# A change to a kernel

A Trainium2 kernel in raw Bass. Each change is traced through the code before it is run; then its result is given, and at the end why.

## The inputs

From the reference program:

~~~python
D_MODEL = 2048
BATCH = 1
SEQ = 512
DEPTH = 1
PLE_DIM = 256
ATT_HEADS = 16
ATT_HD = 64
ATT_W = ATT_HEADS * ATT_HD
ROT_DIM = ATT_HD // 4
ROPE_THETA = 500000.0
DILATION_CFG = ((128, 1), (512, 4), (2048, 16))
HG_HEADS = 8
HG_DK = 128
HG_DV = 128
HG_W = HG_HEADS * HG_DV
HG_F = HG_HEADS * HG_DK
HG_CHUNK = 64
MIX_W = ATT_W + HG_W
SPLITS = (ATT_W, ATT_W, ATT_W, ATT_W,
          HG_F, HG_F, HG_F, HG_W, HG_W)
IN_W = sum(SPLITS)
SPLIT_IDX = [int(i) for i in np.cumsum(SPLITS)[:-1]]
EPS = 1e-6
NEG = -1e30
DEPTH_2 = 2
HEAD_DIM = 128
RET_HEADS = 6
RET_W = RET_HEADS * HEAD_DIM
RET_CHUNK = 128
DIFF_HEADS = 4
DIFF_QK = HEAD_DIM // 2
DIFF_W = DIFF_HEADS * HEAD_DIM
Q_BLOCK = 128
LRU_W = 768
LRU_BLOCKS = 8
LRU_BW = LRU_W // LRU_BLOCKS
CONV_W = 4
LRU_C = 8.0
D_MIX = RET_W + DIFF_W + LRU_W
SPLIT_SIZES = (RET_W, RET_W, RET_W, RET_W,
               DIFF_W, DIFF_W, DIFF_W, DIFF_W,
               LRU_W, LRU_W)
D_IN = sum(SPLIT_SIZES)
def setup_inputs(seed=0):
    out = dict(first_inputs(seed))
    for name, value in second_inputs(seed + 1).items():
        if name != "x":
            out[name + "_2"] = value
    return out
def setup_inputs(seed=0):
    import zlib
    import numpy as np
    out = dict(_drawn_inputs(seed))
    spreads = {}
    factors = {'lb_fwd': 8.0,
     'lb_bwd': 8.0,
     'diff_lambda_k1_2': 2.853,
     'diff_subln_g_2': 3.597,
     'lru_ba_2': 64.0,
     'lru_bx_2': 63.673,
     'lru_conv_b_2': 3.939}
    for name, (base, spread) in spreads.items():
        noise = np.random.default_rng([zlib.crc32(name.encode()), seed]).standard_normal(out[name].shape)
        drawn = base * np.exp(spread * noise) if base else spread * noise
        out[name] = __import__('jax').numpy.asarray(drawn.astype(out[name].dtype))
    for name, factor in factors.items():
        out[name] = (out[name] * factor).astype(out[name].dtype)
    return out
~~~

## The kernel

This version passes the check below. Parts that the changes do not touch are left out, as marked.

~~~python
import math
from contextlib import ExitStack
import numpy as np
import concourse.bass as bass
from concourse import mybir
F32 = mybir.dt.float32
F32R = mybir.dt.float32r
U8 = mybir.dt.uint8
I32 = mybir.dt.int32
ACT = mybir.ActivationFunctionType
ALU = mybir.AluOpType
AX = mybir.AxisListType
P = 128
S = 512
D = 2048
KT = D // P
EPS = 1e-6
NEG = -1e30
ROWS = 36
E_ROW = 16
X_ROW = 14
PRIMED = 1
# ... lines 23 to 27 left out
ATT_W, ATT_HD = 1024, 64
HG_HEADS = 8
PAIRS = 8
LAYERS = 2
RET_HEADS, DIF_HEADS, LRU_TILES = 6, 4, 6
CHUNK_DECAY = [math.exp(128 * math.log1p(-2.0 ** (-5.0 - h))) for h in range(RET_HEADS)]
LRU_BW = 96
T_PP, T_HGG, T_HG, T_ATT, T_OUT, T_PG, T_L2 = 0, 2, 10, 42, 74, 90, 106
R_LX, R_RET, R_DIF, R_LG, R_OUT, PER_LAYER = 0, 6, 30, 46, 52, 68
NT = T_L2 + LAYERS * PER_LAYER
G_PRE, G_POST, G_PLE, G_HG, LBF, LBB = 0, 16, 32, 48, 49, 65
PAR1 = 81
G2_PRE, G2_POST, G2_SUB, CONV_W, CONV_B, BA, BX, LAM = 0, 16, 32, 33, 57, 63, 69, 75
PAR2 = 81
C_INV, C_EPS, C_LAM = 0, 3, 4
CST = 8
# ... lines 44 to 58 left out
class Tile:
    def __init__(self, c, *terms):
        self.c, self.terms = c, terms
    def plus(self, n):
        return Tile(self.c + n, *self.terms)
    def times(self, k, add=0):
        v = self.c * k + add
        for m, i in self.terms:
            v = i * (m * k) + v
        return v
    def pair(self):
        v = self.c // 2
        for m, i in self.terms:
            v = i * (m // 2) + v
        return v
    @property
    def odd(self):
        return self.c % 2
def build(nc, wt, xT, pT, pos1, pos2, par1, par2, dlam, gw, cst, idn, masks, bias, dec, cmask, out):
    ctx = ExitStack()
    with ctx:
        sems = {}
        def sb(name, shape, dt=F32):
            return ctx.enter_context(nc.sbuf_tensor(name, shape, dt))
        def sem(name):
            if name not in sems:
                sems[name] = ctx.enter_context(nc.semaphore(name))
            return sems[name]
# ... lines 87 to 89 left out
        WH = sb("w_high", [P, KT, P], F32R)
        WL = sb("w_low", [P, KT, P], F32R)
        UH = sb("u_high", [P, KT, S], F32R)
        UL = sb("u_low", [P, KT, S], F32R)
        MIX = sb("mixed", [P, KT, S])
        W = sb("work", [P, ROWS, S])
        work_at = nc.sbuf_base - ROWS * S * 4
        XW = nc.alloc_sbuf_tensor_at("next_weights", [P, 16, S], F32R, offset=work_at + E_ROW * S * 4)
        XV = nc.alloc_sbuf_tensor_at("out_weights", [P, 8, S], F32R, offset=work_at + X_ROW * S * 4)
        MSK = sb("level_masks", [P, 8, P], U8)
        ONES = sb("ones", [P, P])
        IDN = sb("identity", [P, P])
        PR1 = sb("params_1", [P, PAR1])
        PR2 = sb("params_2", [P, LAYERS, PAR2])
        LB = sb("lower_bounds", [P, 4, 8])
        DL = sb("lambda_vectors", [P, LAYERS * 4, 64])
        CS = sb("constants", [P, CST])
        SM = sb("small", [P, 64])
# ... lines 108 to 110 left out
        Z = [ctx.enter_context(nc.psum_tensor(f"z{i}", [P, S], F32)) for i in range(2)]
        SC = [ctx.enter_context(nc.psum_tensor(f"scores{i}", [P, S], F32)) for i in range(2)]
        TP = [ctx.enter_context(nc.psum_tensor(f"turned{i}", [P, S], F32)) for i in range(2)]
        OB = ctx.enter_context(nc.psum_tensor("o_bank", [P, S], F32))
        VB = ctx.enter_context(nc.psum_tensor("v_bank", [P, S], F32))
        def row(r, n=1):
            return W[:, r, :] if n == 1 else W[:, r:r + n, :]
# ... lines 118 to 120 left out
        H = 0
        E = E_ROW
        SQ0, SQ1, ACC, RSTD = 32, 33, 34, 35
# ... lines 124 to 142 left out
        GW, XJ, XC = 9, 12, 16
        SPARE = {2: SC[0], 3: SC[1]}
        PG_BANK = {2: SC[0], 3: SC[1]}
        LX_BANK = {2: SC[0], 3: SC[1], 4: TP[0], 5: TP[1]}
        XHI, XLO = (0, 8), (4, 12)
        def four(r, buf=None):
# ... lines 149 to 154 stand in the diff
        ATT_BANKS = [TP[0], TP[1], OB, VB]
        block = ctx.enter_context(nc.Block())
        @block.sync
        def _(sp):
            def load(t):
                sp.dma_start(RAW[:, t.odd, :], wt[t.times(1)]).then_inc(sem("w_raw1" if t.odd else "w_raw0"), 16)
# ... lines 161 to 168 left out
            with sp.Fori(1, NT // 2) as g:
                for o in range(2):
                    t = Tile(o, (2, g))
                    sp.wait_ge(sem("l_ready"), t.times(4, -4))
# ... lines 173 to 188 left out
                        WH[:, 4 * q:4 * q + 4, :].bitcast(F32), ALU.subtract).then_inc(sem("l_ready"), 1)
# ... lines 190 to 194 left out
                        four(XHI[x] + q, buf).bitcast(F32), ALU.subtract).then_inc(sem("l_ready"), 1)
            def add_residual(tiles):
                pool.wait_ge(sem("x0_loaded"), 16)
                pool.wait_ge(sem("h_loaded"), LAYERS * 64 + 64)
# ... lines 199 to 202 left out
                        pool.tensor_tensor(W[:, m, :], W[:, m, :], MIX[:, m, :], ALU.add).then_inc(sem("h_new"), 1)
# ... lines 204 to 226 left out
        def _(pe):
            def quarter(t, q, gen=None, spare=None, behind=2):
                bank = Z[t.odd] if spare is None else spare
                if q == 0 and spare is None:
                    if t.c in (T_HGG, T_HGG + 1) and not t.terms:
                        pe.wait_ge(sem("e_out"), 16)
                    else:
                        pe.wait_ge(sem("z_free"), t.times(1, 1 - T_HGG - behind))
                pe.wait_ge(sem("l_ready"), t.times(4, q + 1))
                for k in range(4 * q, 4 * q + 4):
                    if gen is not None:
                        pe.wait_ge(sem("u_ready"), gen * 16 + k + 1)
                    for n, (w, u) in enumerate(((WH, UH), (WH, UL), (WL, UH))):
# ... lines 240 to 259 stand in the diff
                    pe.wait_ge(sem("z_free"), t.times(1, -T_HGG if block == 1 else -T_HGG - 1))
                if k % 4 == 0:
                    pe.wait_ge(sem("l_ready"), t.times(4, 4 + q + 1))
                pe.wait_ge(sem("u_ready"), gen * 16 + k + 1)
                c = slice((k - 4 * q) * P, (k - 4 * q + 1) * P)
                hi = [XV[:, XHI[0] + q, c], WH[:, k, :]]
                lo = [XV[:, XLO[0] + q, c], WL[:, k, :]]
# ... lines 267 to 270 left out
                if k % 4 == 3:
                    mm.then_inc(sem("w_free"), 2)
# ... lines 273 to 279 left out
            def sum_rows(src, bank, wait, done):
                pe.wait_ge(*wait)
                pe.matmul(bank[:], ONES[:], src, start=True, stop=True).then_inc(sem(done), 1)
            def sum_rows_last(n):
                pe.wait_ge(sem("sq_used"), PRIMED + n + 15)
                pe.matmul(OB[:], ONES[:], row(ACC), start=True, stop=False)
                pe.wait_ge(sem("sq_ready"), n + 16)
                pe.matmul(OB[:], ONES[:], row(SQ1), start=False, stop=True).then_inc(sem("sq_used"), 1)
# ... lines 288 to 316 left out
                    turn_v(row(VT), (sem("z_free"), j * 4 + (T_HG + 4 - T_HGG)), "hv_turned")
# ... lines 318 to 395 left out
                    turn_v(row(VTA), (sem("z_free"), T_L2 + l * PER_LAYER + R_RET + 4 * h + 3 - T_HGG), "rv_turned")
# ... lines 397 to 487 left out
            for m in range(KT):
                t, n = divmod(m, 8)
                if n % 2 == 0:
                    pe.wait_ge(sem("l_ready"), 4 * t + n // 2 + 1)
# ... lines 492 to 497 left out
                mm.then_inc(sem("w_free") if n % 2 else sem("e_even"), 1)
            for m in range(8):
                for q in range(4):
                    quarter(Tile(T_HGG + m), q, 0 if m == 0 else None, SPARE.get(m), 4 if m in (4, 5) else 2)
                if m == 2:
                    pe.wait_ge(sem("consts"), 16)
                    pe.wait_ge(sem("ones_set"), 1)
                    sum_rows(row(ACC), OB, (sem("sq_used"), PRIMED + 16), "ss_done")
            step(Tile(T_HG))
            with pe.Fori(1, HG_HEADS) as i:
                step(Tile(T_HG, (4, i)), work="hg", j=i - 1)
            step(Tile(T_ATT), work="hg", j=HG_HEADS - 1)
            step(Tile(T_ATT + 4), work="att", j=0, between={7: lambda: pe.wait_ge(sem("hg_done"), PRIMED + HG_HEADS)})
            with pe.Fori(2, PAIRS) as i:
                step(Tile(T_ATT, (4, i)), work="att", j=i - 1, late=i - 2)
# ... lines 513 to 534 stand in the diff
                        if m == 4 and q == 1:
                            sum_rows(row(ACC), OB, (sem("sq_used"), PRIMED + l * 32 + 64), "ss_done")
                step(Tile(T_L2 + R_RET, (PER_LAYER, l)), behind=(6, 6, 2, 2))
                for h in range(1, RET_HEADS + 1):
                    if h == 1:
                        pe.wait_ge(sem("gw_loaded"), l * 16 + 16)
# ... lines 541 to 552 left out
                last = l * DIF_HEADS + DIF_HEADS - 1
                for m in range(4, LRU_TILES):
                    for q in range(4):
                        quarter(Tile(T_L2 + R_LG + m, (PER_LAYER, l)), q)
                        if (m, q) == (4, 0):
                            dif_values(last, 2)
                            dif_turn(last, 3)
                        if (m, q) == (5, 0):
                            dif_values(last, 3)
                        if (m, q) == (5, 2):
# ... lines 563 to 573 stand in the diff
                n = t.plus(1)
                act.wait_ge(sem("w_raw1" if n.odd else "w_raw0"), n.pair() * 16 + 16)
                act.wait_ge(sem("w_free"), t.times(4, q + 1) if taken is None else taken)
                act.activation(WH[:, 4 * q:4 * q + 4, :],
                               RAW[:, n.odd, 512 * q:512 * q + 512].rearrange("p (k c) -> p k c", k=4),
                               ACT.Copy).then_inc(sem("h_ready"), 1)
            def high_apart(t, q, x, buf=None):
                act.wait_ge(sem("w_raw1" if t.odd else "w_raw0"), t.pair() * 16 + 16)
                act.activation(four(XHI[x] + q, buf),
                               RAW[:, t.odd, 512 * q:512 * q + 512].rearrange("p (k c) -> p k c", k=4),
                               ACT.Copy).then_inc(sem("h_ready"), 1)
            def copy(dst, src, done=None, **kw):
                i = act.activation(dst, src, ACT.Copy, **kw)
                if done:
                    i.then_inc(sem(done), 1)
            def inv_root(bank, dst, width, wait, done, out=None):
                act.wait_ge(*wait)
                act.activation(dst, bank[:], ACT.Ln, bias=CS[:, C_EPS:C_EPS + 1], scale=1.0 / width)
                act.drain()
                act.activation(dst if out is None else out, dst, ACT.Exp, scale=-0.5).then_inc(sem(done), 1)
# ... lines 594 to 655 left out
            def ret_work(j, p, load=None, b=None, cl=None):
                if p == 9:
                    if cl is not None:
                        act.wait_ge(sem("cl_ready"), cl)
                    for g in range(2):
                        act.wait_ge(sem("gate_done"), j * 2 + g + 1)
                        act.wait_ge(sem("scan_done"), PRIMED + j)
                        act.activation(row(LR + g), SC[g][:], ACT.Exp, bias=SM[:, 32 + 6 * g + b:33 + 6 * g + b],
                                       scale=-1.0).then_inc(sem("gate_read"), 1)
# ... lines 665 to 697 left out
            def dif_work(j, p, late=None):
                at = GROUPED
                if p in at["softmax"]:
                    a = at["softmax"][p]
                    w = (a + 1) * P
                    for hd in range(2):
# ... lines 704 to 706 left out
                        act.activation(row(PRB + hd)[:, 0:w], row(SMR + hd)[:, 0:w], ACT.Exp, bias=SM[:, hd:hd + 1],
                                       scale=-1.0, accum_out=SM[:, 2 + hd:3 + hd]).then_inc(sem("dexp_done"), 1)
# ... lines 709 to 719 left out
            def step(t, gate=None, gates=None, hg=None, work=None, j=None, apart=False, between={}, **kw):
                for p in range(16):
# ... lines 722 to 731 left out
                    if hg is not None and p in (3, 7, 11):
                        act.wait_ge(sem("sg_bounded"), hg * 3 + p // 4 + 1)
                        sigmoid(SE, "sg_exp")
                    if hg is not None and p == 15:
                        hg_copies(hg, 1)
                    if gate is not None and p == 15:
# ... lines 738 to 773 stand in the diff
                            high(tt, q)
                    act.wait_ge(sem("w_free"), tt.times(4, 4) if taken is None else taken)
                    act.wait_ge(sem("sq_used"), PRIMED + used)
                    bank = Z[s] if bank is None else bank
                    act.activation(row(SQ0 + s), bank[:], ACT.Square).then_inc(sem("sq_ready"), 1)
                    copy(MIX[:, m, :], bank[:], "z_free", scale=gain[:, bass.ds(m, 1)])
                for s in range(2):
                    one(t.plus(s), s, s, n, s == 0 or pair, taken=t.times(4, 8) if pair else None, bank=FIRST[1 if n == 16 else 2][s])
                    if loads:
                        loads[s]()
                for s in range(2):
                    one(t.plus(2 + s), 2 + s, s, n + s + 1, bank=None if s else OUT_BANK)
                with act.Fori(2, KT // 2 - 1) as i:
                    for s in range(2):
                        one(Tile(t.c + s, *t.terms, (2, i)), i * 2 + s, s, i * 2 + n + s - 1)
                one(t.plus(14), 14, 0, n + 13)
                if last == "three":
# ... lines 791 to 800 stand in the diff
                                  ).then_inc(sem(done), 16)
            act.dma_start(MIX[:, 14:16, :], pT.rearrange("k p t -> p k t")).then_inc(sem("p_loaded"), 16)
            act.dma_start(PR1[:], par1).then_inc(sem("cs_loaded"), 16)
            act.dma_start(CS[:], cst).then_inc(sem("cs_loaded"), 16)
            act.preload_act_table_set("natural_log_exp_and_others")
# ... lines 806 to 808 left out
            for q in range(4):
                act.wait_ge(sem(f"w_first{q}" if q < 3 else "w_raw0"), 16)
                act.activation(WH[:, 4 * q:4 * q + 4, :], RAW[:, 0, 512 * q:512 * q + 512].rearrange("p (k c) -> p k c", k=4),
                               ACT.Copy).then_inc(sem("h_ready"), 1)
# ... lines 813 to 818 left out
            for m in range(KT):
                if m % 2 == 0:
                    act.wait_ge(sem("e_even"), m // 2 + 1)
                else:
                    act.wait_ge(sem("w_free"), m // 2 + 1)
# ... lines 824 to 892 left out
            def next_output(q):
                high(Tile(T_OUT + 1), q, 4 * T_OUT + 2 * q + 2)
            step(Tile(T_OUT - 4), gate=PAIRS + 7, work="att", j=PAIRS - 2, late=PAIRS - 3, apart=True,
                 between={p: lambda q=q: operand_quarter(q) for p, q in ((13, 0), (14, 1), (15, 2))})
            step(None, work="att", j=PAIRS - 1, late=PAIRS - 2, at=LAST_PAIR, between={0: lambda: operand_quarter(3), 6: late_tile,
                 **{p: lambda q=q: next_output(q) for p, q in ((5, 0), (9, 1), (13, 2))}})
            act.wait_ge(sem("att_done"), PRIMED + PAIRS)
            copy(UH[:, 15, :], MIX[:, 15, :], "uh_ready")
            def layer_params(l):
                for n in range(2):
                    act.wait_ge(sem("lam_dot"), l + 1)
                    act.activation(SM[:, 10 + n:11 + n], SM[:, 8 + n:9 + n], ACT.Exp).then_inc(sem("lam_exp"), 1)
# ... lines 905 to 915 stand in the diff
                act.wait_ge(sem("w_free"), t.times(4, 4))
                act.activation(row(SQ0 + s), (Z[s] if bank is None else bank)[:], ACT.Exp, scale=-1.0).then_inc(sem("z_free"), 1)
            def pg_square(m, s, cnt):
                act.wait_ge(sem("pg_prod"), cnt)
                act.activation(row(SQ0 + s), MIX[:, m, :], ACT.Square).then_inc(sem("sq_ready"), 1)
                act.drain()
                copy(MIX[:, m, :], MIX[:, m, :], scale=PR1[:, G_PLE:G_PLE + 16][:, bass.ds(m, 1)])
# ... lines 923 to 933 left out
            with act.Fori(2, KT // 2 - 1) as i:
                for s in range(2):
                    m = i * 2 + s
                    pg_slot(Tile(T_PG + s, (2, i)), m, s, ((i * 2 + (s - 1), 1 - s, i * 2 + s),))
            pg_slot(Tile(T_PG + 14), 14, 0, ((13, 1, 14),))
            for q in range(4):
                high_apart(Tile(T_L2), q, 0)
# ... lines 941 to 955 stand in the diff
                                  ).then_inc(sem("h_stored"), 16)
                for m in range(KT):
                    act.wait_ge(sem("sq_used"), PRIMED + l * 32 + 48 + max(m - 1, 0))
                    act.activation(row(SQ0 + m % 2), row(H + m), ACT.Square).then_inc(sem("sq_ready"), 1)
                    if m == 3:
                        high(Tile(T_L2 + 2, (PER_LAYER, l)), 3, three + 12)
                    if m in (5, 8, 11, 14):
                        high(Tile(T_L2 + R_LX + 3, (PER_LAYER, l)), m // 3 - 1)
                act.wait_ge(sem("w_free"), three + 12)
# ... lines 965 to 967 left out
                for m in range(4, LRU_TILES):
                    for q in range(4):
                        high(Tile(T_L2 + R_LX + m, (PER_LAYER, l)), q)
                        if m == 4 and q == 2:
                            inv_root(OB, row(RSTD), D, (sem("ss_done"), l + 2), "rstd_ready")
# ... lines 973 to 976 left out
                act.dma_start(W[:, GW:GW + 3, :], gw[l].rearrange("p (r t) -> p r t", r=3)).then_inc(sem("gw_loaded"), 16)
# ... lines 978 to 982 left out
                step(Tile(T_L2 + R_RET, (PER_LAYER, l)), gate=l * 16 + 16,
                     between={p: lambda n=n: join(n) for p, n in ((1, 0), (3, 1), (10, 2), (13, 3))})
# ... lines 985 to 995 left out
                last = l * DIF_HEADS + DIF_HEADS - 1
# ... lines 997 to 1004 left out
                for q in range(4):
# ... lines 1006 to 1012 left out
                    if q == 2:
                        act.wait_ge(sem("dif_done"), PRIMED + last + 1)
# ... lines 1015 to 1018 left out
                def next_output(q):
                    high(t.plus(1), q, t.times(4, 2 * q + 2))
                for q in range(3):
                    next_output(q)
                def behind_second():
                    next_output(3)
                    load_h(out, "h_loaded")
                    if l + 1 < LAYERS:
# ... lines 1027 to 1033 stand in the diff
                act.dma_start(out[a:b].rearrange("m p t -> p m t"), W[:, H + a:H + b, :]).then_inc(sem("h_stored"), 16)
            act.wait_ge(sem("h_stored"), LAYERS * 64 + 96)
            act.wait_ge(sem("last_stored"), 64)
        @block.vector
        def _(v):
            def wait_apart(name, value):
                value = value if isinstance(value, int) else v.to_reg(value)
                v.wait_ge(sem("ones_set"), 1)
                v.wait_ge(sem(name), value)
            def rstd_mul(t, dst, bank=None, taken=None):
                v.drain()
                v.wait_ge(sem("w_free"), t.times(4, 4) if taken is None else taken)
                v.tensor_tensor(dst, (Z[t.odd] if bank is None else bank)[:], row(RSTD), ALU.mult).then_inc(sem("z_free"), 1)
# ... lines 1047 to 1063 left out
                v.wait_ge(sem("w_free"), t.times(4, 4))
# ... lines 1065 to 1070 left out
                i.then_inc(sem("z_free"), 1)
# ... lines 1072 to 1124 left out
            def merge(bank, levels):
                for slot, n in enumerate(levels):
                    src = bank[:, slot * P:(slot + 1) * P]
# ... lines 1128 to 1347 left out
            def low_tile(m, n, src, scale):
                v.wait_ge(sem("uh_ready"), m + 1 + n)
                hi = UH[:, m, :].bitcast(F32)
                if scale is None:
                    v.tensor_tensor(UL[:, m, :], src[:, m, :], hi, ALU.subtract).then_inc(sem("u_ready"), 1)
                else:
                    v.scalar_tensor_tensor(out=UL[:, m, :], in0=src[:, m, :], scalar=scale[:, bass.ds(m, 1)], in1=hi,
                                           op0=ALU.mult, op1=ALU.subtract).then_inc(sem("u_ready"), 1)
# ... lines 1356 to 1358 left out
            def sum_squares(n, last=True):
                def one(s, cnt, first=False):
                    v.wait_ge(sem("sq_ready"), cnt)
                    if first:
                        i = v.tensor_copy(row(ACC), row(SQ0))
                    else:
                        i = v.tensor_tensor(row(ACC), row(ACC), row(SQ0 + s), ALU.add)
                    i.then_inc(sem("sq_used"), 1)
                    v.drain()
# ... lines 1368 to 1375 left out
            def scale_tile(m):
                v.tensor_tensor(MIX[:, m, :], MIX[:, m, :], ROOT[:], ALU.mult).then_inc(sem("tile_scaled"), 1)
            def scale_tiles(m, k):
                r = ROOT[:]
                r = bass.AP(r.tensor, r.offset, [r.ap[0], [0, k], [1, S]])
                v.tensor_tensor(MIX[:, m:m + k, :], MIX[:, m:m + k, :], r, ALU.mult)
            def add_tiles(m, k):
# ... lines 1383 to 1401 stand in the diff
                    v.tensor_tensor(DL[:, 4 * l + 2 * n, :], DL[:, 4 * l + 2 * n, :], DL[:, 4 * l + 2 * n + 1, :], ALU.mult)
                v.drain()
                for n in range(2):
                    i = v.tensor_reduce(SM[:, 8 + n:9 + n], DL[:, 4 * l + 2 * n, :], AX.X, ALU.add)
                i.then_inc(sem("lam_dot"), 1)
                lam = PR2[:, l, LAM:LAM + 6]
# ... lines 1408 to 1506 left out
            for i in (1, 2):
                step(Tile(T_HG + 4 * i), hg=i, work="hg", j=i - 1,
                     between={p: lambda i=i, n=n: angles(i + 1, n) for p, n in ((6, 0), (10, 1), (13, 2))})
# ... lines 1510 to 1526 left out
            step(Tile(T_OUT - 4), rot=tb, scales=sc1, take="qt_ready", gate=(15, 15), open_gate=True, work="att", j=PAIRS - 2,
                 late=PAIRS - 3)
            step(None, work="att", j=PAIRS - 1, late=PAIRS - 2, at=LAST_PAIR, fin=15,
                 between={p: lambda p=p: low_some(p) for p in range(8)})
            v.drain()
# ... lines 1532 to 1538 stand in the diff
                v.drain()
                v.tensor_tensor(MIX[:, m, :], row(SQ0 + s), MIX[:, m, :], ALU.mult).then_inc(sem("pg_prod"), 1)
            def pg_sum(s, cnt, first=False):
                v.wait_ge(sem("sq_ready"), cnt)
                if first:
                    i = v.tensor_copy(row(ACC), row(SQ0))
                else:
                    i = v.tensor_tensor(row(ACC), row(ACC), row(SQ0 + s), ALU.add)
                i.then_inc(sem("sq_used"), 1)
# ... lines 1548 to 1552 left out
            for a, b, loads in ((1, 4, ()), (4, 6, (1,)), (6, 7, (2, 3))):
                for q in loads:
                    v.wait_ge(sem(f"e{q}_loaded"), 16)
                with v.Fori(a, b) as i:
                    for s in range(2):
                        pg_tile(i * 2 + s, s, i * 2 + (T_PG + s - 1))
# ... lines 1559 to 1567 stand in the diff
                    if m == LRU_TILES - 1:
                        for n in range(2):
                            lru_conv(n, l)
                    rstd_mul(Tile(T_L2 + R_LX + m, (PER_LAYER, l)), row(XC + m + 1), LX_BANK.get(m),
                             4 * (T_L2 + l * PER_LAYER) + 12 if m < 3 else None)
                v.wait_ge(sem("tab2_loaded"), l * 48 + 48)
# ... lines 1574 to 1581 left out
                step(Tile(T_L2 + R_RET, (PER_LAYER, l)), rot=(CTR, STR, 64), scales=scr, ret=l * RET_HEADS, gate=(gl, 0),
                     between={p: lambda m=m: lru_conv(m, l) for p, m in ((0, 2), (4, 3), (7, 4), (9, 5))})
# ... lines 1584 to 1614 left out
            v.wait_ge(sem("h_loaded"), LAYERS * 64 + 64)
# ... lines 1616 to 1630 left out
def cols(v):
    return v.reshape(-1, P).T
def constants():
# ... lines 1634 to 1654 left out
    for w, dil in ((128, 1), (512, 4), (2048, 16)):
        half = (w // 2) // dil
        count += (d % dil == 0) & (np.abs(d) // dil <= half)
    bias = np.where(count > 0, np.log(np.maximum(count, 1)), NEG).astype(np.float32)
    bias = np.ascontiguousarray(bias.reshape(4, P, S).transpose(1, 0, 2))
# ... lines 1660 to 1668 left out
def layout(i):
# ... lines 1670 to 1676 left out
    parts = [pp, w1[order1], tiles(np.concatenate([i["w_out"][0][ATT_W:], i["w_out"][0][:ATT_W]])), tiles(i["w_pg"][0])]
# ... lines 1678 to 1690 left out
        both = []
# ... lines 1692 to 1720 left out
~~~

## The check

Each version is built for the chip and then run in the instruction-level simulator with its race detector on. The run must end, and the outputs must be finite and agree with the reference within bounds. A version can fail by a data race, a semaphore race, a deadlock, NaN or inf, wrong values, a read of memory that it has not written, or a refusal by the build. The simulator fills memory that was never written with NaN and refuses most reads of bytes that still belong to an earlier tile. The race detector takes semaphore waits and drains, with what follows from them, as order. Queue order serves between TensorE's matmuls and transposes, except in the row-tile case below; on another engine it does not order a compute instruction's write after an earlier compute instruction's read, whatever the distance. It also counts as data races, when nothing orders them, two engines on one PSUM bank and 32-partition quadrant, reads included; two matmuls from different row tiles of one tiling mode into one bank and quadrant; and two Pool instructions in which different Q7 cores both read or both write the same 16 partitions, the cores being counted from each operand's start partition. A wait on an engine's compute instruction covers its earlier compute instructions. Most reads of SBUF or PSUM bytes last written under another tensor's name are refused, padding included.

## Change 1, to the kernel above

~~~diff
--- before.py
+++ after.py
@@ -149,6 +149,8 @@
             return (XW if buf is None else buf)[:, r, :].rearrange("p (k c) -> p k c", k=4)
         PH, PL = UL[:, 12:14, :], UL[:, 14:16, :]
         ROOT = TP[1]
+        SPLIT_BANK, SUM_BANK, ROOTS = [TP[0], VB], SC[1], [TP[1], SC[1]]
+        HALVES = [slice(0, S // 2), slice(S // 2, S)]
         OUT_BANK = SC[0]
         FIRST = {1: [Z[0], Z[1]], 2: [Z[0], VB]}
         LAST = [SC[0], SC[1], TP[0], OB, Z[0], Z[1]]
@@ -240,20 +242,55 @@
                         mm = pe.matmul(bank[:], w[:, k, :], u[:, k, :], start=(k == 0 and n == 0),
                                        stop=(k == KT - 1 and n == 2))
                 mm.then_inc(sem("w_free"), 1)
-            def three_tiles(t, gen):
-                pe.wait_ge(sem("z_free"), t.times(1, -T_HGG))
-                for q in range(4):
-                    pe.wait_ge(sem("l_ready"), t.times(4, 8 + q + 1))
-                    for k in range(4 * q, 4 * q + 4):
-                        pe.wait_ge(sem("u_ready"), gen * 16 + k + 1)
-                        c = slice((k - 4 * q) * P, (k - 4 * q + 1) * P)
-                        hi = [XW[:, r + q, c] for r in XHI] + [WH[:, k, :]]
-                        lo = [XW[:, r + q, c] for r in XLO] + [WL[:, k, :]]
-                        for x, bank in enumerate((Z[0], Z[1], SC[0])):
-                            for n, (w, u) in enumerate(((hi, UH), (hi, UL), (lo, UH))):
-                                mm = pe.matmul(bank[:], w[x], u[:, k, :], start=(k == 0 and n == 0),
-                                               stop=(k == KT - 1 and n == 2))
-                    mm.then_inc(sem("w_free"), 3)
+            def three_tiles(t, gen, g, n, at):
+                pe.wait_ge(sem("z_free"), t.times(1, -T_HGG - 1))
+                for half, cols in enumerate(HALVES):
+                    for q in range(4):
+                        if half == 0:
+                            pe.wait_ge(sem("l_ready"), t.times(4, 8 + q + 1))
+                        for k in range(4 * q, 4 * q + 4):
+                            if half == 0:
+                                pe.wait_ge(sem("u_half"), g * 16 + k + 1)
+                            else:
+                                pe.wait_ge(sem("u_ready"), gen * 16 + k + 1)
+                            c = slice((k - 4 * q) * P, (k - 4 * q + 1) * P)
+                            hi = [XW[:, r + q, c] for r in XHI] + [WH[:, k, :]]
+                            lo = [XW[:, r + q, c] for r in XLO] + [WL[:, k, :]]
+                            for x, bank in enumerate((Z[0], Z[1], SC[0])):
+                                for i, (w, u) in enumerate(((hi, UH), (hi, UL), (lo, UH))):
+                                    mm = pe.matmul(bank[:, cols], w[x], u[:, k, cols], start=(k == 0 and i == 0),
+                                                   stop=(k == KT - 1 and i == 2))
+                            if half == 0 and k == at:
+                                sum_second_half(n)
+                        if half == 1:
+                            mm.then_inc(sem("w_free"), 3)
+            def split_tile(t, n, g, at):
+                pe.wait_ge(sem("z_free"), t.times(1, -1 - T_HGG))
+                for half, cols in enumerate(HALVES):
+                    for q in range(4):
+                        if half == 0:
+                            pe.wait_ge(sem("l_ready"), t.times(4, q + 1))
+                        for k in range(4 * q, 4 * q + 4):
+                            for i, (w, u) in enumerate(((WH, UH), (WH, UL), (WL, UH))):
+                                mm = pe.matmul(SPLIT_BANK[half][:, cols], w[:, k, :], u[:, k, cols], start=(k == 0 and i == 0),
+                                               stop=(k == KT - 1 and i == 2))
+                        if half == 1:
+                            mm.then_inc(sem("w_free"), 1)
+                            if q == at:
+                                sum_first_half(n, g)
+                    if half == 0:
+                        mm.then_inc(sem("z_half"), 1)
+            def sum_first_half(n, g):
+                c = HALVES[0]
+                pe.wait_ge(sem("sq_used"), PRIMED + n + 15)
+                pe.matmul(SUM_BANK[:, c], ONES[:], row(ACC)[:, c], start=True, stop=False)
+                pe.wait_ge(sem("sq_half"), g + 1)
+                pe.matmul(SUM_BANK[:, c], ONES[:], row(SQ1)[:, c], start=False, stop=True).then_inc(sem("sum_half"), 1)
+            def sum_second_half(n):
+                c = HALVES[1]
+                pe.matmul(OB[:, c], ONES[:], row(ACC)[:, c], start=True, stop=False)
+                pe.wait_ge(sem("sq_ready"), n + 16)
+                pe.matmul(OB[:, c], ONES[:], row(SQ1)[:, c], start=False, stop=True).then_inc(sem("sq_used"), 1)
             def pair_step(t, k, gen, block=1):
                 q = k // 4
                 if k == 0:
@@ -513,22 +550,26 @@
             step(None, work="att", j=PAIRS - 1, late=PAIRS - 2, at=LAST_PAIR, between={p: lambda p=p: pair_step(Tile(T_OUT), p - 1, 1) for p in range(1, 16)})
             pair_step(Tile(T_OUT), 15, 1)
             third_tiles(Tile(T_OUT))
-            with pe.Fori(2, KT // 2) as i:
+            with pe.Fori(2, KT // 2 - 1) as i:
                 for s in range(2):
                     for q in range(4):
                         quarter(Tile(T_OUT + s, (2, i)), q)
-            sum_rows_last(16)
-            three_tiles(Tile(T_PG), 2)
+            for q in range(4):
+                quarter(Tile(T_OUT + 14), q)
+            split_tile(Tile(T_OUT + 15), 16, 0, 0)
+            three_tiles(Tile(T_PG), 2, 0, 16, 1)
             for m in range(3, 6):
                 for q in range(4):
                     quarter(Tile(T_PG + m), q, None, PG_BANK.get(m), 4)
-            with pe.Fori(3, KT // 2) as i:
+            with pe.Fori(3, KT // 2 - 1) as i:
                 for s in range(2):
                     for q in range(4):
                         quarter(Tile(T_PG + s, (2, i)), q)
-            sum_rows_last(32)
+            for q in range(4):
+                quarter(Tile(T_PG + 14), q)
+            split_tile(Tile(T_PG + 15), 32, 1, 2)
             for l in range(LAYERS):
-                three_tiles(Tile(T_L2 + l * PER_LAYER), l * 2 + 3)
+                three_tiles(Tile(T_L2 + l * PER_LAYER), l * 2 + 3, l + 1, 64 if l else 32, 1 if l else 4)
                 for m in range(3, LRU_TILES):
                     for q in range(4):
                         quarter(Tile(T_L2 + R_LX + m, (PER_LAYER, l)), q, None, LX_BANK[m])
@@ -563,11 +604,18 @@
                             dif_turn_back(last)
                 two_tiles(Tile(T_L2 + R_OUT + l * PER_LAYER), l * 2 + 4)
                 third_tiles(Tile(T_L2 + R_OUT + l * PER_LAYER))
-                with pe.Fori(2, KT // 2) as i:
+                with pe.Fori(2, KT // 2 - 1) as i:
                     for s in range(2):
                         for q in range(4):
                             quarter(Tile(T_L2 + R_OUT + l * PER_LAYER + s, (2, i)), q)
-                sum_rows_last(l * 32 + 64)
+                for q in range(4):
+                    quarter(Tile(T_L2 + R_OUT + l * PER_LAYER + 14), q)
+                if l + 1 < LAYERS:
+                    split_tile(Tile(T_L2 + R_OUT + l * PER_LAYER + 15), l * 32 + 64, l + 2, 0)
+                else:
+                    for q in range(4):
+                        quarter(Tile(T_L2 + R_OUT + l * PER_LAYER + 15), q)
+                    sum_rows_last(l * 32 + 64)
         @block.scalar
         def _(act):
             def high(t, q, taken=None):
@@ -738,36 +786,40 @@
                         gate_sigmoid(gate)
                     if gates is not None and q == 3:
                         gate_sigmoid(gates + s)
-            def operand(t, src, scale=None, new=None, late=None, weights=True, done=None, taken=None, third=None):
-                act.wait_ge(sem("w_free"), t.times(4))
-                for q, (a, b) in enumerate(((0, 8), (8, 12), (12, 14), (14, 16))):
-                    if late is not None and a == 14:
-                        act.wait_ge(*late)
-                    parts = ((0, 2), (2, 5), (5, 8)) if third is not None and q == 0 else ((a, b),)
-                    for n, (x, y) in enumerate(parts):
-                        with act.Fori(x, y) as m:
-                            if new is not None:
-                                act.wait_ge(sem("h_new"), m + 1 + new)
-                            if scale is None:
-                                act.activation(UH[:, m, :], src[:, m, :], ACT.Copy).then_inc(sem("uh_ready"), 1)
-                            else:
-                                act.activation(UH[:, m, :], src[:, m, :], ACT.Copy,
-                                               scale=scale[:, bass.ds(m, 1)]).then_inc(sem("uh_ready"), 1)
-                        if third is not None and q == 0:
-                            high(t.plus(1), n + 1, third - 2 + n)
-                    if weights:
-                        high(t, q)
-                    if done is not None:
-                        done(q, a, b)
-                    if taken is not None and q < 3:
-                        high(t.plus(2), q, taken + 3 * q)
+            def root_half(half, wait, done):
+                c = HALVES[half]
+                act.wait_ge(*wait)
+                act.activation(row(ACC)[:, c], (OB if half else SUM_BANK)[:, c], ACT.Ln, bias=CS[:, C_EPS:C_EPS + 1], scale=1.0 / D)
+                act.drain()
+                act.activation(ROOTS[half][:, c], row(ACC)[:, c], ACT.Exp, scale=-0.5).then_inc(sem(done), 1)
+            def operand(t, g, new, second, scale=None, done=None):
+                n = t.times(4)
+                steps = {0: lambda: high(t.plus(1), 1, n - 2), 3: lambda: high(t.plus(1), 2, n - 1), 5: lambda: high(t.plus(1), 3, n)}
+                for half, cols in enumerate(HALVES):
+                    for m in range(KT):
+                        if half:
+                            act.wait_ge(sem("h_new"), m + 1 + new)
+                        else:
+                            act.wait_ge(sem("h_half"), g * 16 + m + 1)
+                        act.activation(UH[:, m, cols], W[:, H + m, cols], ACT.Copy,
+                                       scale=1.0 if scale is None else scale[:, m:m + 1]).then_inc(sem("uh_ready" if half else "uh_half"), 1)
+                        if half == 0 and m in steps:
+                            steps[m]()
+                        if half == 0 and m in second:
+                            second[m]()
+                        if half and m in (7, 11, 13, 15):
+                            q = (7, 11, 13, 15).index(m)
+                            if done is not None:
+                                done(q, *((0, 8), (8, 12), (12, 14), (14, 16))[q])
+                            if q < 3:
+                                high(t.plus(2), q, n + 3 + 3 * q)
             def squares(t, n):
                 for m in range(KT):
                     act.wait_ge(sem("sq_used"), PRIMED + n + max(m - 1, 0))
                     act.activation(row(SQ0 + m % 2), row(H + m), ACT.Square).then_inc(sem("sq_ready"), 1)
                     if m % 4 == 3:
                         high(t, m // 4)
-            def out_slots(t, n, gain, root, loads=(), last="next", pair=False):
+            def out_slots(t, n, gain, root, loads=(), last="next", pair=False, split=None):
                 def one(tt, m, s, used, first=False, quarters=4, taken=None, bank=None):
                     for q in range(quarters):
                         if not first:
@@ -791,10 +843,22 @@
                     for x in range(2):
                         for q in range(4):
                             high_apart(t.plus(16 + x), q, x)
-                one(t.plus(15), 15, 1, n + 14, quarters=0)
                 if last == "three":
+                    a = HALVES[0]
+                    act.wait_ge(sem("z_half"), split + 1)
+                    act.wait_ge(sem("sq_used"), PRIMED + n + 14)
+                    act.activation(row(SQ1)[:, a], SPLIT_BANK[0][:, a], ACT.Square).then_inc(sem("sq_half"), 1)
+                    copy(MIX[:, 15, a], SPLIT_BANK[0][:, a], scale=gain[:, 15:16])
                     high(t.plus(17), 0, t.times(4, 61))
-                inv_root(OB, row(ACC), D, (sem("sq_used"), PRIMED + n + 16), root, ROOT[:])
+                    root_half(0, (sem("sum_half"), split + 1), "root_half")
+                else:
+                    one(t.plus(15), 15, 1, n + 14, quarters=0)
+                    inv_root(OB, row(ACC), D, (sem("sq_used"), PRIMED + n + 16), root, ROOT[:])
+            def out_second(t, n, gain):
+                b = HALVES[1]
+                act.wait_ge(sem("w_free"), t.times(4, 64))
+                act.activation(row(SQ1)[:, b], SPLIT_BANK[1][:, b], ACT.Square).then_inc(sem("sq_ready"), 1)
+                copy(MIX[:, 15, b], SPLIT_BANK[1][:, b], "z_free", scale=gain[:, 15:16])
             def load_h(src, done):
                 for g in range(4):
                     act.dma_start(W[:, H + 4 * g:H + 4 * g + 4, :], src[4 * g:4 * g + 4].rearrange("m p t -> p m t")
@@ -905,11 +969,11 @@
                 act.wait_ge(sem("lam_abs"), l + 1)
                 act.activation(SM[:, 18:24], SM[:, 12:18], ACT.Exp, scale=-1.0).then_inc(sem("lam_e"), 1)
             out_slots(Tile(T_OUT), 16, PR1[:, G_POST:G_POST + 16], "root_ready",
-                      (lambda: None, lambda: (next_output(3), load_h(xT, "h_loaded"), layer_params(0))), last="three", pair=True)
+                      (lambda: None, lambda: (next_output(3), load_h(xT, "h_loaded"), layer_params(0))), last="three", pair=True, split=0)
             def load_e(q, a, b):
                 act.dma_start(MIX[:, a:b, :], e_dram[a:b].rearrange("m p t -> p m t")).then_inc(sem(f"e{q}_loaded"), 16)
-            operand(Tile(T_PG), W[:, H:H + 16, :], new=0, weights=False, done=load_e, taken=4 * T_PG + 3,
-                    third=4 * T_PG)
+            operand(Tile(T_PG), 0, 0, {2: lambda: out_second(Tile(T_OUT), 16, PR1[:, G_POST:G_POST + 16]),
+                                       4: lambda: root_half(1, (sem("sq_used"), PRIMED + 32), "root_ready")}, done=load_e)
             high(Tile(T_PG + 2), 3, 4 * T_PG + 12)
             def pg_evict(t, s, cnt, bank=None):
                 act.wait_ge(sem("sq_used"), PRIMED + cnt)
@@ -941,15 +1005,31 @@
             pg_square(14, 0, 15)
             for q in range(4):
                 high_apart(Tile(T_L2 + 1), q, 1)
-            pg_evict(Tile(T_PG + 15), 1, 32 + 14)
-            for q in range(4):
-                high(Tile(T_L2 + 1), q, 4 * T_L2 - 3 + q)
-            pg_square(15, 1, 16)
-            inv_root(OB, row(ACC), D, (sem("sq_used"), PRIMED + 48), "root_ready", ROOT[:])
+            def pg_evict_half(half, wait, done):
+                c = HALVES[half]
+                act.wait_ge(*wait)
+                act.activation(row(SQ1)[:, c], SPLIT_BANK[half][:, c], ACT.Exp, scale=-1.0).then_inc(sem(done), 1)
+            def pg_square_half(half, wait, done):
+                c = HALVES[half]
+                act.wait_ge(*wait)
+                act.activation(row(SQ1)[:, c], MIX[:, 15, c], ACT.Square).then_inc(sem(done), 1)
+                act.drain()
+                copy(MIX[:, 15, c], MIX[:, 15, c], scale=PR1[:, G_PLE + 15:G_PLE + 16])
+            act.wait_ge(sem("sq_used"), PRIMED + 32 + 14)
+            pg_evict_half(0, (sem("z_half"), 2), "ze_half")
+            high(Tile(T_L2 + 1), 0, 4 * T_L2 - 3)
+            pg_square_half(0, (sem("pg_half"), 1), "sq_half")
+            root_half(0, (sem("sum_half"), 2), "root_half")
             for l in range(LAYERS):
                 three = 4 * (T_L2 + l * PER_LAYER)
-                operand(Tile(T_L2, (PER_LAYER, l)), W[:, H:H + 16, :], PR2[:, l, G2_PRE:G2_PRE + 16], l * 16 + 16,
-                        weights=False, taken=three + 3, third=three if l else None)
+                if l:
+                    second = {2: lambda: out_second(Tile(T_L2 + R_OUT), 64, PR2[:, 0, G2_POST:G2_POST + 16]),
+                              4: lambda: root_half(1, (sem("sq_used"), PRIMED + 80), "root_ready")}
+                else:
+                    second = {1: lambda: pg_evict_half(1, (sem("w_free"), 4 * T_L2), "z_free"),
+                              4: lambda: pg_square_half(1, (sem("pg_prod"), 16), "sq_ready"),
+                              6: lambda: root_half(1, (sem("sq_used"), PRIMED + 48), "root_ready")}
+                operand(Tile(T_L2 + l * PER_LAYER), l + 1, l * 16 + 16, second, PR2[:, l, G2_PRE:G2_PRE + 16])
                 act.wait_ge(sem("h_new"), l * 16 + 32)
                 for g in range(4):
                     act.dma_start(out[4 * g:4 * g + 4].rearrange("m p t -> p m t"), W[:, H + 4 * g:H + 4 * g + 4, :]
@@ -1027,7 +1107,7 @@
                         layer_params(l + 1)
                 out_slots(Tile(T_L2 + R_OUT, (PER_LAYER, l)), l * 32 + 64, PR2[:, l, G2_POST:G2_POST + 16], "root_ready",
                           loads=(lambda: act.wait_ge(sem("h_stored"), l * 64 + 64), behind_second),
-                          last="three" if l + 1 < LAYERS else "none", pair=True)
+                          last="three" if l + 1 < LAYERS else "none", pair=True, split=l + 2)
             n = LAYERS * 16 + 16
             for a, b in ((0, 2), (2, 4), (4, 6), (6, 8), (8, 9), (9, 10)):
                 act.wait_ge(sem("h_new"), n + b)
@@ -1383,19 +1463,41 @@
                 v.drain()
                 v.tensor_tensor(W[:, H + m:H + m + k, :], W[:, H + m:H + m + k, :], MIX[:, m:m + k, :],
                                 ALU.add).then_inc(sem("h_new"), k)
-            def new_operand(root, n, loaded, scale=None):
-                wait_apart("root_ready", root)
+            def new_operand(root, n, g, loaded, scale=None, between={}):
+                wait_apart("root_half", g + 1)
                 v.wait_ge(sem("x0_loaded"), 16)
                 v.wait_ge(sem("h_loaded"), loaded)
-                lows = 0
-                for m, k in ((0, 1), (1, 1), (2, 1), (3, 1), (4, 2), (6, 2), (8, 2), (10, 2), (12, 2), (14, 2)):
-                    scale_tiles(m, k)
-                    add_tiles(m, k)
-                    while lows < m:
-                        low_tile(lows, n, W[:, H:H + 16, :], scale)
-                        lows += 1
-                for m in range(lows, 16):
-                    low_tile(m, n, W[:, H:H + 16, :], scale)
+                for half, cols in enumerate(HALVES):
+                    if half:
+                        wait_apart("root_ready", root)
+                    lows = 0
+                    for m, k in ((0, 1), (1, 1), (2, 2), (4, 2), (6, 2), (8, 2), (10, 2), (12, 2), (14, 2)):
+                        b = ROOTS[half][:, cols]
+                        b = bass.AP(b.tensor, b.offset, [b.ap[0], [0, k], [1, S // 2]])
+                        v.tensor_tensor(MIX[:, m:m + k, cols], MIX[:, m:m + k, cols], b, ALU.mult)
+                        v.drain()
+                        x = W[:, H + m:H + m + k, cols]
+                        v.tensor_tensor(x, x, MIX[:, m:m + k, cols], ALU.add).then_inc(sem("h_new" if half else "h_half"), k)
+                        while lows < m:
+                            low_half(lows, n, g, half, scale)
+                            lows += 1
+                        if half == 0 and m in between:
+                            between[m]()
+                    for m in range(lows, KT):
+                        low_half(m, n, g, half, scale)
+            def low_half(m, n, g, half, scale):
+                c = HALVES[half]
+                if half:
+                    v.wait_ge(sem("uh_ready"), m + 1 + n)
+                else:
+                    v.wait_ge(sem("uh_half"), g * 16 + m + 1)
+                hi = UH[:, m, c].bitcast(F32)
+                done = "u_ready" if half else "u_half"
+                if scale is None:
+                    v.tensor_tensor(UL[:, m, c], W[:, H + m, c], hi, ALU.subtract).then_inc(sem(done), 1)
+                else:
+                    v.scalar_tensor_tensor(out=UL[:, m, c], in0=W[:, H + m, c], scalar=scale[:, m:m + 1], in1=hi,
+                                           op0=ALU.mult, op1=ALU.subtract).then_inc(sem(done), 1)
             def layer_params(l):
                 v.wait_ge(sem("par_loaded"), 32 * LAYERS)
                 for n in range(2):
@@ -1532,7 +1634,7 @@
             low_tile(15, 16, MIX[:], None)
             layer_params(0)
             sum_squares(16, last=False)
-            new_operand(1, 32, 64)
+            new_operand(1, 32, 0, 64)
             def pg_tile(m, s, cnt):
                 v.wait_ge(sem("z_free"), cnt)
                 sigmoid_of(SQ0 + s)
@@ -1559,9 +1661,19 @@
                         pg_sum(s, i * 2 + 32 + s + 1)
             pg_tile(14, 0, T_PG + 13)
             pg_sum(0, 47)
-            pg_tile(15, 1, T_PG + 14)
+            def pg_last_half(half, wait, done):
+                c = HALVES[half]
+                v.wait_ge(*wait)
+                s = row(SQ1)[:, c]
+                v.tensor_scalar(s, s, 1.0, None, ALU.add)
+                v.drain()
+                v.reciprocal(s, s)
+                v.drain()
+                v.tensor_tensor(MIX[:, 15, c], s, MIX[:, 15, c], ALU.mult).then_inc(sem(done), 1)
+            pg_last_half(0, (sem("ze_half"), 1), "pg_half")
             for l in range(LAYERS):
-                new_operand(l + 2, l * 32 + 48, l * 64 + 64, PR2[:, l, G2_PRE:G2_PRE + 16])
+                new_operand(l + 2, l * 32 + 48, l + 1, l * 64 + 64, PR2[:, l, G2_PRE:G2_PRE + 16],
+                            {} if l else {2: lambda: pg_last_half(1, (sem("z_free"), T_PG + 16 - T_HGG), "pg_prod")})
                 sum_squares(l * 32 + 48)
                 wait_apart("rstd_ready", l + 2)
                 for m in range(LRU_TILES):
~~~

### Trace

1. Hunks, in the diff's order.
   - Names: SPLIT_BANK = TP[0], VB; SUM_BANK = SC[1]; ROOTS = TP[1], SC[1]; HALVES = columns 0:256, 256:512.
   - PE: `three_tiles` by halves; new `split_tile`, `sum_first_half`, `sum_second_half`; semaphores z_half, sum_half, sq_half, u_half.
   - PE main: tile 15 of the out, PG and layer-0 out phases is split; the last layer keeps `sum_rows_last`.
   - ACT: `root_half`, new `operand`, `out_slots(split=)`, `out_second`, PG tile 15 by halves (ze_half, pg_half).
   - DVE: `new_operand` and `low_half` by halves, `pg_last_half`.

2. Is tile 15's bank free? `split_tile` waits z_free >= t-1-T_HGG, the same value as `quarter` with behind=2, so tiles through 13 are evacuated. TP[0] and VB held older tiles or attention data. VB as FIRST[2][1] belongs to out tile 1, counted in z_free. For attention, PE passed u_ready for every operand tile, and ACT's last piece waits att_done. Closed.

3. PE against ACT on one bank: half 0 ends with `z_half`, and ACT then reads TP[0] while PE writes VB. `sum_first_half` writes SC[1]. `out_second` and `pg_evict_half(1)` read VB after w_free reaches 4*T_OUT+64 or 4*T_L2, the end of the tile. PE is then on Z[0], Z[1], SC[0] and OB. No bank is shared.

4. has_written: the Trainium skill's PSUM page says a `first_mm` clears bits over the bank but keeps data. In `three_tiles` half 0 completes all 48 matmuls of a bank before half 1 starts there, so half 0's sums stay. The two row sums lie in SC[1] and OB, so neither group interrupts the other. Sound.

5. Can three_tiles overwrite tile 14 or 15? Its wait is z_free >= t-T_HGG-1, tiles through 14. Tile 14 was in Z[0], 13 in Z[1], and 15 is in TP[0]/VB. SC[0] last held tile 2. The relaxed wait matches the banks.

6. Counters.
   - z_half, sq_half, sum_half and root_half each rise once per split. T_OUT: split=0, g=0, waits 1. PG: literal 2, g=1. Layer-0 out: split=2, g=2, waits 3. DVE waits root_half g+1 = 1, 2, 3.
   - root_ready: values 1, 2, 3, then 4 from the last layer.
   - sq_used: DVE supplies n+15 and PE's second half supplies n+16. ACT waits PRIMED+32, +48, +80 for n = 16, 32, 64, which agrees.
   - z_free for PG tile 15: T_PG+16-T_HGG = T_PG+14, the old number.
   - u_half, uh_half, h_half: 16 per g; u_ready, uh_ready and h_new keep their old totals.

7. UH/UL overwritten while PE still reads? ACT writes UH[:, m, 0:256] after `sum_half`, later than all of split half 0. PE half 1 reads only 256:512. UH half 1 follows `second`, whose first member waits for the last w_free of the tile. UL half 0 follows uh_half, UL half 1 follows uh_ready. Ordered both ways.

8. Weights: the split tile increments w_free only in half 1, after quarter q has served both halves. `high(t.plus(17), 0, 4*T_OUT+61)` waits quarter 0; `steps` wait n-2, n-1, n for quarters 1 to 3. `high(t.plus(2), q, n+3+3*q)` follows the 3 increments of three_tiles half 1. XW rows 16 and up are rewritten by `rstd_mul` at 4T+12, after both halves' reads.

9. Is there a cycle around T_PG? PE at half 0, k=1 needs u_half 2. DVE's trip m=2 scales and adds tiles 2 and 3, then does lows 0 and 1, needing uh_half 2. ACT does m=0 (w_free n-2, reached after the first sum), m=1, m=2, then `out_second`, m=3, m=4, `root_half(1)` waiting sq_used 33. PE's `sum_second_half(16)` needs sq_ready 32 from `out_second`. Nothing in that chain needs the root. At T_OUT, at=0 puts the first sum after quarter 0; its sq_half comes before ACT's wait. No cycle.

10. Around T_L2, l=0: at=2, so quarters 0 to 2 finish, then the sum. ACT: evict half 0 (ze_half), high quarter 0, then waits pg_half from DVE, gives sq_half, and waits sum_half. In the operand: after m=1, evict half 1 (w_free 4*T_L2). DVE's `between[2]` waits that z_free after lows 0 and 1 and gives pg_prod 16. ACT m=4 needs h_half 5, from DVE's next trip; then squares. PE at k=4 needs u_half 5, low 4 in DVE's trip m=6, which needs uh_half 5, already given. Low 5 needs uh_half 6, from ACT m=5. ACT m=6 then waits sq_used 49 and PE gives it. It runs through.

11. Half 1: ACT m=7 waits w_free n+3, needing u_ready for tiles 0 to 3; m=11 needs tiles through 7; m=13 needs through 11, all lows whose UH is already copied. DVE's trip 12 does lows 10 and 11, with uh_ready for 11 present before ACT's high at m=13. No cycle.

12. SQ1 and ACC: `pg_evict_half(0)` waits sq_used PRIMED+46, the read of tile 13's square. `root_half(0)` writes ACC columns 0:256 only after sum_half, PE having read them. PE still reads ACC 256:512, disjoint. ACC half 1 is overwritten after sq_used n+16. The later squares into SQ1 wait sq_used PRIMED+48 or more, after PE's last SQ1 read.

13. ROOTS[1] in SC[1] against PE's tile 3 (PG_BANK[3] or LX_BANK[3]), whose `quarter` has no z_free wait: PE first passed u_ready for tile 15, which DVE increments after its last root read. The same covers TP[1] for LX tile 5.

14. DVE chains: multiply, drain, add; `low_half` of an older tile follows a later drain or, for 14 and 15, uh_half 16, which follows h_half 16. `pg_last_half` drains between its three operations. MIX 15 half 1 is written by DVE, then by ACT after pg_prod, and is read after root_ready. `load_e` overwrites MIX[a:b] after h_new of tile b-1 in half 1, later than both halves' reads.

15. Operands: two-tile views are [P, 2, 256] with a step-0 root, one PSUM input each, fp32 outputs. ACT writes fp32 to PSUM. All legal. The left-out Pool lines are unchanged and follow h_ready in the same order.

16. Forecast: no fault is found in the printed lines. The riskiest new access is DVE's read of ROOTS[1] in SC[1] beside PE's next tile in that bank, closed by `pe.wait_ge(sem("u_ready"), gen * 16 + k + 1)`. The version should pass.

Verdict before the run: it passes the check (chance of passing: 85 in 100).

### Result

The version passed the check. It also gave the right result on a Trainium2 chip.

## Why change 1 passed

A near version failed with a data race:

~~~text
PsumBankConflict: PSUM bank conflict (core 0): Activation READ(turned0) and the earlier PE WRITE(turned0) both use PSUM bank 4, partitions 0-31, and nothing orders them: the earlier instruction is PE instruction #6621 and engine Activation is only synchronized with PE instructions through #6609.
Prior Instruction I-3596 :  PE Matmult out=[dt.float32@turned0_set+256:[[512, 128], [1, 256]]] in=[dt.float32r@u_high_set+1792:[[8192, 128], [1, 256]], dt.float32r@w_low_set+384:[[2048, 128], [1, 128]]] start_tensor_calc=False stop_tensor_calc=False tile_size=(128, 128) tile_position=(0, 0)  update:S[w_free]++1
[cut]
~~~

From that version to this one (the hunks that bear on the fault; 2 others are left out):

~~~diff
--- before.py
+++ after.py
@@ -150,5 +150,5 @@
         PH, PL = UL[:, 12:14, :], UL[:, 14:16, :]
         ROOT = TP[1]
-        SPLIT_BANK, SUM_BANK = TP[0], VB
+        SPLIT_BANK, SUM_BANK, ROOTS = [TP[0], VB], SC[1], [TP[1], SC[1]]
         HALVES = [slice(0, S // 2), slice(S // 2, S)]
         OUT_BANK = SC[0]
@@ -273,5 +273,5 @@
                         for k in range(4 * q, 4 * q + 4):
                             for i, (w, u) in enumerate(((WH, UH), (WH, UL), (WL, UH))):
-                                mm = pe.matmul(SPLIT_BANK[:, cols], w[:, k, :], u[:, k, cols], start=(k == 0 and i == 0),
+                                mm = pe.matmul(SPLIT_BANK[half][:, cols], w[:, k, :], u[:, k, cols], start=(k == 0 and i == 0),
                                                stop=(k == KT - 1 and i == 2))
                         if half == 1:
@@ -848,6 +848,6 @@
                     act.wait_ge(sem("z_half"), split + 1)
                     act.wait_ge(sem("sq_used"), PRIMED + n + 14)
-                    act.activation(row(SQ1)[:, a], SPLIT_BANK[:, a], ACT.Square).then_inc(sem("sq_half"), 1)
-                    copy(MIX[:, 15, a], SPLIT_BANK[:, a], scale=gain[:, 15:16])
+                    act.activation(row(SQ1)[:, a], SPLIT_BANK[0][:, a], ACT.Square).then_inc(sem("sq_half"), 1)
+                    copy(MIX[:, 15, a], SPLIT_BANK[0][:, a], scale=gain[:, 15:16])
                     high(t.plus(17), 0, t.times(4, 61))
                     root_half(0, (sem("sum_half"), split + 1), "root_half")
@@ -858,6 +858,6 @@
                 b = HALVES[1]
                 act.wait_ge(sem("w_free"), t.times(4, 64))
-                act.activation(row(SQ1)[:, b], SPLIT_BANK[:, b], ACT.Square).then_inc(sem("sq_ready"), 1)
-                copy(MIX[:, 15, b], SPLIT_BANK[:, b], "z_free", scale=gain[:, 15:16])
+                act.activation(row(SQ1)[:, b], SPLIT_BANK[1][:, b], ACT.Square).then_inc(sem("sq_ready"), 1)
+                copy(MIX[:, 15, b], SPLIT_BANK[1][:, b], "z_free", scale=gain[:, 15:16])
             def load_h(src, done):
                 for g in range(4):
@@ -1009,5 +1009,5 @@
                 c = HALVES[half]
                 act.wait_ge(*wait)
-                act.activation(row(SQ1)[:, c], SPLIT_BANK[:, c], ACT.Exp, scale=-1.0).then_inc(sem(done), 1)
+                act.activation(row(SQ1)[:, c], SPLIT_BANK[half][:, c], ACT.Exp, scale=-1.0).then_inc(sem(done), 1)
             def pg_square_half(half, wait, done):
                 c = HALVES[half]
~~~

The easiest place to break is tile 15. ACT reads its first half while PE is still computing the second half. `z_half` is incremented when half 0 ends. ACT waits `z_half`, then runs Square and `copy` on columns 0:256, while PE goes straight on to columns 256:512.

Separate columns do not help. The PSUM page and the stated check both count bank and quadrant, not address. The protection is `SPLIT_BANK` = `[TP[0], VB]` with `SPLIT_BANK[half][:, cols]`: half 1 goes to VB while ACT reads TP[0]. VB is read only after `w_free` reaches the tile's end.

The near version kept both halves in `TP[0]`. Its message names an Activation READ of turned0 against PE's write at `turned0_set+256`. The operands `u_high_set+1792` (3*512+256) and `w_low_set+384` (3*128) give k=3 in half 1. The `w_free` update marks the end of quarter 0. ACT was synchronized through #6609 and the write is #6621, 12 matmuls later. That is one quarter of 4 k values times 3, so #6609 is likely the `z_half` matmul. The reader is likely the Square in `out_slots`; the message names no ACT instruction. PE's partial sum goes to `SUM_BANK`, now SC[1], because VB is taken by half 1.

The trace in hindsight. The forecast was right. Step 3 decided it: ACT reads TP[0] while PE writes VB, the exact pair that the near version left in one bank.

The main slip is in step 9: "Trip m=2 scales and adds tiles 2 and 3, then does lows 0 and 1". By `while lows < m`, low 0 is done in trip m=1 and only low 1 in trip m=2. `u_half` still reaches 2 in trip m=2, so the no-cycle finding stands. Two smaller slips change nothing either. Step 8's "XW rows 16 and up" should be rows of `W`, since `XW` has 16 rows, 0 to 15, laid over `W` from row 16. In step 14, low 14 waits `uh_half` 15 (plus 16 per g), not 16; `h_half` rises by 2 for tiles 14 and 15 together, so the order holds.

Step 16 ranks the read of `ROOTS[1]` beside PE as riskiest; the near run points to `SPLIT_BANK` instead. Step 15 rests on left-out Pool lines, and step 2 partly on left-out attention lines. The pass settles both doubts for the checker, and the right result on the chip is separate evidence.

To carry over. When a PSUM tile is split so that one engine reads the first half while PE writes the second, check that the halves lie in different banks (or quadrants). Separate columns and a semaphore at the end of the first half do not order the read against the later writes.
